# A change to a kernel

A Trainium2 kernel in raw Bass. Each change is traced through the code before it is run; then its result is given, and at the end why.

## The inputs

From the reference program:

~~~python
D_MODEL = 1024
BATCH = 1
SEQ = 2048
DEPTH = 2
N_META = 16
N_MIXERS = 2
N_CONV_LAYERS = (DEPTH + 1) // 2
N_GLA_LAYERS = DEPTH // 2
DN_ALPHA = (2 * DEPTH) ** 0.25
DN_BETA = (8 * DEPTH) ** -0.25
LN_EPS = 1e-5
RMS_EPS = 1e-6
CONV_CH = D_MODEL
CONV_TAPS = 31
CONV_IN = 3 * CONV_CH
GLA_HEADS = 4
GLA_DK = D_MODEL // 2
GLA_DV = D_MODEL
GLA_HK = GLA_DK // GLA_HEADS
GLA_HV = GLA_DV // GLA_HEADS
GLA_GATE_RANK = 16
GLA_TAU = 16.0
GLA_CHUNK = 64
GLA_IN = 2 * GLA_DK + 2 * GLA_DV + GLA_GATE_RANK
DEPTH_2 = 1
D_MIX = D_MODEL
D_ATTN = D_MIX // 2
D_POOL = D_MIX - D_ATTN
HEAD_DIM = 64
N_Q_HEADS = D_ATTN // HEAD_DIM
N_KV_HEADS = 2
Q_PER_KV = N_Q_HEADS // N_KV_HEADS
D_KV = N_KV_HEADS * HEAD_DIM
WINDOW = 128
BLOCK = 128
N_BUCKETS = 32
MAX_DISTANCE = 128
POOL_WINDOWS = (2, 4, 8, 16)
N_POOL_GROUPS = len(POOL_WINDOWS)
POOL_GROUP = D_POOL // N_POOL_GROUPS
D_IN = 2 * D_ATTN + 2 * D_KV + 2 * D_POOL
EPS = 1e-6
NEG = -1e30
_drawn_inputs = setup_inputs
def setup_inputs(seed=0):
    out = dict(first_inputs(seed))
    for name, value in second_inputs(seed + 1).items():
        if name != "x":
            out[name + "_2"] = value
    return out
def setup_inputs(seed=0):
    import zlib
    import numpy as np
    out = dict(_drawn_inputs(seed))
    spreads = {}
    factors = {'conv_b_in': 8.0,
     'conv_b_dw': 8.0,
     'conv_norm_g': 8.0,
     'conv_norm_b': 8.0,
     'conv_b_out': 2.975,
     'gla_b_a': 8.0,
     'gla_norm_g': 8.0,
     'attn_sink_2': 8.0}
    for name, (base, spread) in spreads.items():
        noise = np.random.default_rng([zlib.crc32(name.encode()), seed]).standard_normal(out[name].shape)
        drawn = base * np.exp(spread * noise) if base else spread * noise
        out[name] = __import__('jax').numpy.asarray(drawn.astype(out[name].dtype))
    for name, factor in factors.items():
        out[name] = (out[name] * factor).astype(out[name].dtype)
    return out
~~~

## The kernel

This version passes the check below. Parts that the changes do not touch are left out, as marked.

~~~python
from contextlib import ExitStack
import numpy as np
import concourse.bass as bass
from concourse import mybir
F32 = mybir.dt.float32
F16 = mybir.dt.float16
ACT = mybir.ActivationFunctionType
ALU = mybir.AluOpType
P = 128
D = 1024
KT = D // P
SEQ = 2048
# ... lines 13 to 26 left out
class Mem:
# ... lines 28 to 34 left out
    def sb(self, name, shape, dt=F32):
        return self.ctx.enter_context(self.nc.sbuf_tensor(f"{self.stage}_{name}", shape, dt))
    def ps(self, name, shape, dt=F32):
        return self.ctx.enter_context(self.nc.psum_tensor(f"{self.stage}_{name}", shape, dt))
    def sem(self, name):
        self.sems.append(self.nc.alloc_semaphore(name=f"{self.stage}_{name}"))
        return self.sems[-1]
class Ahead:
    def __init__(self, nc):
        self.nc, self.sem, self.count = nc, nc.alloc_semaphore(name="loaded_ahead"), 0
# ... lines 45 to 78 left out
GROUP = 4 * P
# ... lines 80 to 112 left out
def conv_layer(nc, ahead, out_w, next_loads, xT, conv_w, conv_prm, gate_z, rows_in, vecs, rows_out, C, H_hi, H_lo):
    g_dram, b_dram, bias_dram = vecs
    with ExitStack() as ctx:
        m = Mem(nc, ctx, "cv")
        G, A, Z = 0, 1, 2
# ... lines 118 to 122 left out
        R, R0 = 3, 5
# ... lines 124 to 157 left out
        ident = small[:, :]
# ... lines 159 to 334 left out
        with nc.Block() as block:
# ... lines 336 to 450 left out
            def _(act):
                nc.scalar.preload_act_table_set("silu_and_others")
                def split_w(j, s):
                    i = 3 * j + s
                    act.wait_ge(s_w[i % 2], 16 * (i // 2 + 1))
                    old = j - (3 if s == Z else 2)
# ... lines 457 to 713 left out
            def _(pool):
# ... lines 715 to 801 left out
                nc.gpsimd.affine_select(out=ident, in_=ident, compare_op=ALU.not_equal, fill=1.0, base=0,
                                        pattern=[[-1, P]], channel_multiplier=1).then_inc(s_id, 1)
# ... lines 804 to 912 left out
            def _(dve):
# ... lines 914 to 962 left out
                def out_w_lo(k):
# ... lines 964 to 974 left out
                    nc.vector.scalar_tensor_tensor(out=w_lo(k, c), in0=ws[:, k % 2, :], scalar=WS, in1=w_hi[:, k, :],
                                                   op0=ALU.mult, op1=ALU.subtract).then_inc(o_lo, 1)
                def variance(T):
                    dve.wait_ge(c_msq, T + 1)
                    nc.vector.tensor_tensor(spread_of(T), spread_of(T), mean_part(T), ALU.subtract).then_inc(c_var, 1)
# ... lines 980 to 985 left out
                def normed(T, ks):
# ... lines 987 to 990 left out
                    for i, k in enumerate(ks):
                        nc.vector.tensor_tensor(c_tile(T, k), c_tile(T, k), mean(T), ALU.subtract).then_inc(c_d, 1)
# ... lines 993 to 1034 left out
                def gated_low(T, k):
                    dve.wait_ge(c_hi, T * KT + k + 1)
                    nc.vector.tensor_tensor(c_half(T, k, 1), silu_at(T, k), c_half(T, k, 0), ALU.subtract).then_inc(c_lod, 1)
# ... lines 1038 to 1042 left out
                for s in range(NS + 2):
# ... lines 1044 to 1072 left out
                    if s >= 2:
                        n, at = n_of(s - 2), first_of(s - 2)
                        for h in range(2):
                            dve.wait_ge(s_th, 2 * (s - 2) + h + 1)
                            nc.vector.tensor_tensor(H_lo[:, 4 * h:4 * h + 4, at:at + n],
                                                    turned(s - 2, h).rearrange("p (k n) -> p k n", k=4)[:, :, 0:n],
                                                    H_hi[:, 4 * h:4 * h + 4, at:at + n], ALU.subtract).then_inc(s_tl, 1)
# ... lines 1080 to 1087 left out
def gla_out(nc, ahead, next_loads, rows_in, vecs, rows_out, pre_g, gs, early_w, front, M, H_hi, H_lo):
    g_dram, b_dram = vecs
    with ExitStack() as ctx:
# ... lines 1091 to 1101 left out
        ident, eps = m.sb("ident", [P, P]), m.sb("eps", [P, 2])
# ... lines 1103 to 1116 left out
        s_sq, s_sd2, s_rs2, s_hn = m.sem("h_sq_sum"), m.sem("rms_done"), m.sem("rrms_done"), m.sem("h_normed")
# ... lines 1118 to 1135 left out
        with nc.Block() as block:
            @block.sync
            def _(sp):
# ... lines 1139 to 1147 left out
                for buf, v in ((g_bc, g_dram), (b_bc, b_dram), (pg_bc, pre_g)):
                    sp.dma_start(buf[:, :], bass.AP(v.tensor, v.offset, [[0, P], [1, D]])).then_inc(s_vec, 16)
# ... lines 1150 to 1165 left out
            def _(pool):
                nc.gpsimd.memset(ident[:, :], 0.0).then_inc(s_id, 1)
                pool.wait_ge(s_id, 1)
                nc.gpsimd.affine_select(out=ident[:, :], in_=ident[:, :], compare_op=ALU.not_equal, fill=1.0, base=0,
                                        pattern=[[-1, P]], channel_multiplier=1).then_inc(s_id, 1)
# ... lines 1171 to 1179 left out
            def _(act):
# ... lines 1181 to 1194 left out
                def second_norm(s):
# ... lines 1196 to 1199 left out
                    nc.scalar.activation(hn[:, b], tile(s), ACT.Square, accum_out=s2[:, b, 0:1]).then_inc(s_sq, 1)
                    act.wait_ge(s_sq, s + 1)
# ... lines 1202 to 1255 left out
            def _(dve):
# ... lines 1257 to 1261 left out
                for h in range(2):
                    for k in range(KT):
# ... lines 1264 to 1269 left out
                        nc.vector.scalar_tensor_tensor(out=w_lo[:, k, half(h)], in0=w_in[:, k, half(h)],
                                                       scalar=gs[:, k % 2:k % 2 + 1], in1=w_hi[:, k, half(h)], op0=ALU.mult,
                                                       op1=ALU.subtract).then_inc(s_wl, 1)
# ... lines 1273 to 1298 left out
                def low(s):
                    for h in range(2):
                        dve.wait_ge(s_th, 2 * s + h + 1)
                        nc.vector.tensor_tensor(columns(H_lo, s, h), turned(s, h), columns(H_hi, s, h), ALU.subtract).then_inc(s_tl, 1)
                for s in range(NR + 2):
# ... lines 1304 to 1315 left out
                    if s == END - 1:
                        dve.wait_ge(s_kh, 1)
                        nc.vector.scalar_tensor_tensor(out=wkv[1][:, 0].rearrange("p k n -> p (k n)"), in0=attn_slot(M, 0), scalar=WS,
                                                       in1=wkv[0][:, 0].rearrange("p k n -> p (k n)"), op0=ALU.mult,
                                                       op1=ALU.subtract).then_inc(s_kl, 1)
GH = 4
DK = D // 2 // GH
DV = D // GH
TAU = 16.0
BLK = 32
NB = P // BLK
NG = 1 + SEQ // GROUP
NCH = 1 + SEQ // P
# ... lines 1329 to 1339 left out
def past(n):
    return None if isinstance(n, int) and n <= 0 else n
# ... lines 1342 to 1344 left out
def gla_first_loads(M, w_heads, w_a):
    src = [w_a[:, h * NPIECE:(h + 1) * NPIECE] for h in range(2)]
    src += [w_heads[0, :, q * NPIECE:(q + 1) * NPIECE] for q in range(PIECES)]
    return [(gla_slot(M, i), x) for i, x in enumerate(src)]
def gla_mix(nc, ahead, next_w, next_gain, bias_in, w_heads, w_gate, M, H_hi, H_lo):
    with ExitStack() as ctx:
        m = Mem(nc, ctx, "gm")
        wqk = [m.sb("wqk_hi", [P, KT, 2 * DK], F16), m.sb("wqk_lo", [P, KT, 2 * DK], F16)]
        wvr = [m.sb("wvr_hi", [P, KT, 2 * DV], F16), m.sb("wvr_lo", [P, KT, 2 * DV], F16)]
# ... lines 1354 to 1360 left out
        OM, OR, OL, OX = 0, 4 * NB, 8 * NB, 8 * NB + 4
        OI = [None, OX, OX + 8, OX + 20]
        NSM = OX + 36
        smd = m.sb("block_logs", [P, NSM])
        sme = m.sb("block_decays", [P, 3, NSM])
        q1, k1 = m.sb("q_rel", [P, 2, GROUP]), m.sb("k_rel", [P, 2, GROUP])
        qi, kd = m.sb("q_inter", [P, 2, GROUP]), m.sb("k_state", [P, 2, GROUP])
        first = m.sb("first_group", [P, 4, META])
# ... lines 1369 to 1379 stand in the diff
        loaded = ahead.count
        wa = [vr[:, s, :].bitcast(F16).rearrange("p (k n) -> p k n", k=KT) for s in (0, 1)]
        onehot, rel_bias, copies = bias_in
        oh, rb, vec = vr[0:33, 2, :], vr[0:33, 3, 0:HEADS], vr[0:HEADS, 4, :]
# ... lines 1384 to 1390 stand in the diff
        s_ww = [m.sem(f"w_loaded_wide{a}") for a in range(3)]
        WIDE_PIECES = 8
        s_c = m.sem("constants")
        s_a1p, s_a1 = m.sem("a1_psum"), m.sem("a1_done")
        s_lg, s_q, s_k = m.sem("logit_psum"), m.sem("q_psum"), m.sem("k_psum")
        s_x, s_ab, s_e, s_ln = m.sem("logit"), m.sem("abs"), m.sem("exp_abs"), m.sem("log1p")
        s_g, s_bm = m.sem("log_sigmoid"), m.sem("decay_rel")
        s_sc, s_sd = m.sem("scan"), m.sem("block_logs")
        s_se, s_eq, s_ek = m.sem("block_decays"), m.sem("exp_q"), m.sem("exp_k")
        s_q1, s_k1 = m.sem("q_rel"), m.sem("k_rel")
        s_kv = m.sem("group_ready")
# ... lines 1402 to 1417 stand in the diff
        LEAD = NCH - 13
        CHUNKS = [(hd, G, c, off, n) for hd in range(GH) for G in range(NG) for c, off, n in chunks(G)]
        def v_half(h, cc, n):
            return vr[0:n, cc % VSLOTS, 0:DV].bitcast(F16)[:, h * DV:(h + 1) * DV]
        def before_it(hd, G):
            return (hd - 1, 0) if G == 0 else (hd, G - 2) if G >= 3 else (hd - 1, G + 2)
        def chunks_done(hd, G):
            return hd * NCH + 4 * G + 1
        def buf(x, i, G, w):
            return x[:, G % 2, 0:w] if G else first[:, i, 0:w]
        def decays(G):
            return sme[:, G % 2 if G else 2, :]
        def projections_before(R):
            hd, c = R[0], R[2]
# ... lines 1432 to 1436 left out
        def slots():
            for i in range(len(CHUNKS) + LEAD):
                R = CHUNKS[i - LEAD] if i >= LEAD else None
                V = CHUNKS[i] if i < len(CHUNKS) else None
                yield projections_before(R) if R else [(0, i)] if i < 2 else [], R, V
        def next_pieces(R):
            hd, c = R[0], R[2]
# ... lines 1444 to 1446 left out
        LATE = (GH - 1) * NCH + NCH - 5
        def oT_bank(cc):
            return p_ot if cc < LATE else p_vr[cc % 2][:, 0:2 * P]
        def mixed(hd, c, n):
            T, u = (c - 1) // 4, (c - 1) % 4
            c0, w = group_cols(T) if c else (0, META)
            tiles = M.bitcast(F16).rearrange("p (k l) -> p k l", l=2 * L)
# ... lines 1454 to 1466 left out
        with nc.Block() as block:
            @block.sync
            def _(sp):
# ... lines 1470 to 1490 left out
                sp.wait_ge(s_k, GH * NG)
                sp.wait_ge(s_vr, GH * NCH)
                ahead.load(sp, w_out_room(H_hi), w_out_rows(next_w))
            @block.gpsimd
            def _(pool):
                nc.gpsimd.memset(ident[:, :], 0.0).then_inc(s_c, 1)
# ... lines 1497 to 1509 stand in the diff
                    bl = w // nb
                    blocks = lambda x: x.rearrange("p (i n) -> p i n", n=bl)
                    free = past(chunks_done(*before_it(hd, G)))
                    e = decays(G)
                    pool.wait_ge(s_se, g + 1)
                    if G:
                        pool.wait_ge(s_q1, Q(hd, G))
                        if free is not None:
                            pool.wait_ge(s_o, ROWS(free))
                        nc.gpsimd.tensor_tensor(blocks(buf(qi, 2, G, w)), blocks(buf(q1, 0, G, w)), spread(e[:, OM:OM + nb], bl),
                                                ALU.mult).then_inc(s_kv, 1)
                    pool.wait_ge(s_k1, g + 1)
                    if free is not None:
                        pool.wait_ge(s_kt, free)
                    nc.gpsimd.tensor_tensor(blocks(buf(kd, 3, G, w)), blocks(buf(k1, 1, G, w)), spread(e[:, OR:OR + nb], bl),
                                            ALU.mult).then_inc(s_kv, 1)
# ... lines 1526 to 1532 stand in the diff
                            for c in range(4):
# ... lines 1534 to 1546 stand in the diff
            def _(act):
                nc.scalar.preload_act_table_set("natural_log_exp_and_others")
                act.wait_ge(ahead.sem, loaded)
                def split(hd, qs):
                    for q in qs:
                        if not (isinstance(hd, int) and hd == 0):
# ... lines 1553 to 1556 left out
                        if (v := past(hd * NG)) is not None:
                            act.wait_ge(s_k, v)
                        if q >= QK_PIECES and (v := past(hd * NCH)) is not None:
# ... lines 1560 to 1563 left out
                nc.scalar.activation(vec, p_o[0:HEADS, :], ACT.Copy).then_inc(s_bs, 1)
                act.wait_ge(s_c, NCONST + 2)
                for c in range(NG):
# ... lines 1567 to 1569 left out
                    else:
                        r = slice(32 * (c - 1), 32 * c)
                        nc.scalar.activation(a1[r, :], (p_k, p_q)[c % 2][r, :], ACT.Copy, scale=1.0 / WS).then_inc(s_a1, 1)
                def gate(hd, G):
# ... lines 1574 to 1576 left out
                    if (v := past(g)) is not None:
                        act.wait_ge(s_k1, v)
                    if (v := past(Q(hd, max(G - 1, 0)))) is not None:
# ... lines 1580 to 1599 left out
                def evac(hd, c, n):
# ... lines 1601 to 1606 left out
                    if (v := past(cc + 1 - VSLOTS)) is not None:
                        act.wait_ge(s_ds, v)
                        if ROWS(v):
                            act.wait_ge(s_og, ROWS(v))
                    nc.scalar.activation(v_half(0, cc, n), pv[0:n, 0:DV], ACT.Copy, scale=1.0 / WS).then_inc(s_v, 1)
                    if c:
                        nc.scalar.activation(rs, pv[0:n, DV:2 * DV], ACT.Exp, scale=-1.0 / WS).then_inc(s_re, 1)
                        act.wait_ge(s_re, ROW(hd, c))
                        nc.scalar.activation(rs, rs, ACT.Ln, bias=one[0:n, :]).then_inc(s_rl, 1)
                        act.wait_ge(s_rl, ROW(hd, c))
                        nc.scalar.activation(rs, rs, ACT.Exp, scale=-1.0).then_inc(s_rg, 1)
                def store_hi(hd, c, n):
                    act.wait_ge(s_ot, ROW(hd, c))
                    hi = mixed(hd, c, n)[0]
                    nc.scalar.activation(hi, oT_bank(hd * NCH + c).rearrange("p (j n) -> p j n", j=2)[:, :, 0:n], ACT.Copy).then_inc(s_hi, 1)
                def squares(hd, G, c, off, n):
                    row = ROW(hd, c)
                    act.wait_ge(s_o, row)
                    if row > 1:
                        act.wait_ge(s_og, row - 1)
                        act.wait_ge(s_ot, row - 1)
                    nc.scalar.activation(og[0:n, :], p_o[0:n, 0:DV], ACT.Square, accum_out=ss[0:n, 0:1]).then_inc(s_sq, 1)
                    act.wait_ge(s_sq, row)
                    nc.scalar.activation(ss[0:n, 1:2], ss[0:n, 0:1], ACT.Ln, scale=1.0 / (DV * AS * AS), bias=eps[0:n, :]).then_inc(s_l2, 1)
                    act.wait_ge(s_l2, row)
                    nc.scalar.activation(ss[0:n, 2:3], ss[0:n, 1:2], ACT.Exp, scale=-0.5).then_inc(s_rst, 1)
                for i, (before, R, V) in enumerate(slots()):
                    for group in before:
                        gate(*group)
                    if R and i > LEAD:
                        hd, G, c, off, n = CHUNKS[i - LEAD - 1]
# ... lines 1638 to 1647 left out
            def _(pe):
                def tokens(G, off=0, n=None):
                    c0 = 0 if G == 0 else META + (G - 1) * GROUP + off
                    n = (META if G == 0 else GROUP) if n is None else n
                    return slice(c0, c0 + n), n
                for G in range(NG):
# ... lines 1654 to 1663 left out
                    if G == 1:
                        pe.wait_ge(s_bl, 32)
                        nc.tensor.matmul(p_o[0:HEADS, :], rb, oh, start=True, stop=True).then_inc(s_bp, 1)
                def project(hd, G):
# ... lines 1668 to 1671 left out
                    if (v := past(g)) is not None:
# ... lines 1673 to 1678 left out
                    pe.wait_ge(s_wl, 2 + hd * PIECES + QK_PIECES)
                    both = (p_q, slice(0, DK), s_q1, s_q, past(Q(hd, G - 1))), (p_k, slice(DK, 2 * DK), s_k1, s_k, past(g))
                    for bank, cols, free, done, v in both if G else both[1:]:
                        if v is not None:
                            pe.wait_ge(free, v)
                        for k in range(KT):
# ... lines 1685 to 1691 stand in the diff
                    cc = hd * NCH + c
                    if (v := past(cc - 1)) is not None:
                        pe.wait_ge(s_vl, v)
                        if ROWS(v):
# ... lines 1696 to 1703 stand in the diff
                def scores(hd, G, c, off, n):
# ... lines 1705 to 1720 stand in the diff
                    pe.wait_ge(s_S, cc + 1)
                    if cc == LATE:
                        pe.wait_ge(s_vl, GH * NCH)
                        pe.wait_ge(s_rs, GH * (NCH - 1))
                    if cc >= LATE + 2:
                        pe.wait_ge(s_lo, ROW(hd, c) - 2)
                    for j in range(2):
                        mm = nc.tensor.transpose(oT_bank(cc)[:, j * P:j * P + n], og[0:n, j * P:(j + 1) * P], ident[0:n, 0:n])
                    mm.then_inc(s_ot, 1)
                def outputs(hd, G, c, off, n):
                    cc, w = hd * NCH + c, META if G == 0 else GROUP
                    v_ = [v_half(h, cc, n) for h in range(2)]
                    pe.wait_ge(s_vl, cc + 1)
                    if c:
                        pe.wait_ge(s_S, cc)
                        if (v := past(ROW(hd, c) - 1)) is not None:
# ... lines 1737 to 1743 stand in the diff
                        pe.wait_ge(s_S, v)
                        if cc <= LATE and ROWS(v):
                            pe.wait_ge(s_lo, ROWS(v))
                            pe.wait_ge(s_hi, ROWS(v))
                    three_pass(nc, p_s[:, 0:DV], kdn[0][0:n, :], kdn[1][0:n, :], *v_, True, True).then_inc(s_ds, 1)
                for i, (before, R, V) in enumerate(slots()):
                    for group in before:
                        project(*group)
                    old = None
                    if R:
                        scores(*R)
                        if i > LEAD:
# ... lines 1756 to 1764 stand in the diff
                        old()
                transpose_o(GH - 1, NCH - 1, P)
            @block.vector
            def _(dve):
                dve.wait_ge(ahead.sem, loaded)
                for h in range(2):
# ... lines 1771 to 1773 left out
                    nc.vector.scalar_tensor_tensor(out=wa[1][:, 4 * h:4 * h + 4, :].rearrange("p k n -> p (k n)"),
                                                   in0=gla_slot(M, h), scalar=WS,
                                                   in1=wa[0][:, 4 * h:4 * h + 4, :].rearrange("p k n -> p (k n)"),
                                                   op0=ALU.mult, op1=ALU.subtract).then_inc(s_wl, 1)
                def split(hd, qs):
                    for q in qs:
                        hi, lo = piece(q)
# ... lines 1781 to 1786 stand in the diff
                    g = hd * NG + G
                    w, nb = (META, 1) if G == 0 else (GROUP, 4 * NB)
                    bl = w // nb
                    blocks = lambda x: x.rearrange("p (i n) -> p i n", n=bl)
                    x, l = xg[:, 0:w], lg[:, 0:w]
                    dve.wait_ge(s_ln, g + 1)
                    nc.vector.scalar_tensor_tensor(out=x, in0=x, scalar=0.0, in1=l, op0=ALU.min,
                                                   op1=ALU.subtract).then_inc(s_g, 1)
# ... lines 1795 to 1797 left out
                    for c, off, n in chunks(G):
                        nc.vector.tensor_tensor_scan(bc[:, off:off + n], xg[:, off:off + n],
# ... lines 1800 to 1802 left out
                    mid = bb[:, :, bl // 2 - 1:bl // 2]
                    dve.wait_ge(s_sc, hd * NCH + chunks(G)[-1][0] + 1)
                    nc.vector.tensor_tensor(blocks(x), bb, spread(mid.rearrange("p i a -> p (i a)"), bl),
                                            ALU.subtract).then_inc(s_bm, 1)
                    if (v := past(g)) is not None:
# ... lines 1808 to 1815 left out
                    nc.vector.tensor_tensor(view(OR, nb).rearrange("p (c j) -> p c j", c=nch), spread(last, bpc), mids,
                                            ALU.subtract).then_inc(s_sd, 1)
                    nc.vector.tensor_copy(view(OL, nch), last).then_inc(s_sd, 1)
                    if G:
                        for I in (1, 2, 3):
                            mi = mids[:, :, I:I + 1].rearrange("p c a -> p (c a)")
                            nc.vector.tensor_tensor(view(OI[I], 4 * (I + 1)).rearrange("p (c j) -> p c j", c=4),
                                                    spread(mi, I + 1), mids[:, :, 0:I + 1], ALU.subtract).then_inc(s_sd, 1)
                    both = ((p_q, buf(q1, 0, G, w), l, (s_q, s_eq), Q(hd, G), AS * DK ** -0.5 / WS, s_q1),
                            (p_k, buf(k1, 1, G, w), x, (s_k, s_ek), g + 1, 1.0 / WS, s_k1))
                    for psum, out, e, ready, count, scale, done in both if G else both[1:]:
                        dve.wait_ge(ready[0], count)
# ... lines 1828 to 1834 stand in the diff
                def store_lo(hd, c, n):
                    dve.wait_ge(s_hi, ROW(hd, c))
                    hi, lo = mixed(hd, c, n)
                    nc.vector.tensor_tensor(lo, oT_bank(hd * NCH + c).rearrange("p (j n) -> p j n", j=2)[:, :, 0:n], hi,
                                            ALU.subtract).then_inc(s_lo, 1)
# ... lines 1840 to 1860 stand in the diff
                    if c:
                        dve.wait_ge(s_re, ROW(hd, c))
                    nc.vector.scalar_tensor_tensor(out=v_half(1, cc, n), in0=p_vr[cc % 2][0:n, 0:DV], scalar=1.0 / WS,
                                                   in1=v_half(0, cc, n), op0=ALU.mult, op1=ALU.subtract).then_inc(s_vl, 1)
                def gate_r(hd, c, n):
                    cc = hd * NCH + c
                    rs = vr[0:n, cc % VSLOTS, DV:2 * DV]
                    dve.wait_ge(s_rg, ROW(hd, c))
                    nc.vector.scalar_tensor_tensor(out=rs, in0=p_vr[cc % 2][0:n, DV:2 * DV], scalar=1.0 / (WS * AS), in1=rs,
                                                   op0=ALU.mult, op1=ALU.mult).then_inc(s_rs, 1)
                def state(hd, G, c, off, n):
                    cc = hd * NCH + c
                    dve.wait_ge(s_ds, cc + 1)
                    if (v := past(ROW(hd, c))) is not None:
                        dve.wait_ge(s_o, v)
                    if c == 0:
                        nc.vector.tensor_copy(S[:, :], p_s[:, 0:DV]).then_inc(s_S, 1)
# ... lines 1878 to 1880 left out
                    nc.vector.scalar_tensor_tensor(out=S[:, :], in0=S[:, :], scalar=decays(G)[:, e:e + 1],
                                                   in1=p_s[:, 0:DV], op0=ALU.mult, op1=ALU.add).then_inc(s_S, 1)
                    dve.wait_ge(s_rst, ROW(hd, c))
                    dve.wait_ge(s_rs, ROW(hd, c))
                    nc.vector.scalar_tensor_tensor(out=og[0:n, :], in0=p_o[0:n, 0:DV], scalar=ss[0:n, 2:3],
                                                   in1=vr[0:n, cc % VSLOTS, DV:2 * DV], op0=ALU.mult,
                                                   op1=ALU.mult).then_inc(s_og, 1)
                for i, (before, R, V) in enumerate(slots()):
                    for group in before:
                        gate(*group)
                    if R:
                        rows(*R)
                        if i > LEAD:
                            hd, G, c, off, n = CHUNKS[i - LEAD - 1]
# ... lines 1895 to 1931 left out
def attn_mix(nc, ahead, next_w, w_tiles, sink, copies, early_w, front, M, H_hi, H_lo):
    with ExitStack() as ctx:
# ... lines 1934 to 1943 left out
        sb = m.sb("probs", [P, 3, 2, BAND + 1])
# ... lines 1945 to 1947 left out
        ident = m.sb("ident", [P, P])
# ... lines 1949 to 1954 left out
        p_s, p_t = m.ps("p_scores", [P, 2, 512]), m.ps("p_probsT", [P, 2, 512])
        p_ot = [m.ps(f"p_oT{b}", [P, 512]) for b in range(2)]
        s_w = [m.sem("w_loaded0"), m.sem("w_loaded1")]
        s_wh, s_wl = m.sem("w_hi_done"), m.sem("w_lo_done")
        s_in, s_c = m.sem("small_loaded"), m.sem("constants")
# ... lines 1960 to 1963 left out
        s_vh, s_vl = m.sem("v_hi_done"), m.sem("v_lo_done")
        s_q, s_g, s_qe, s_ql = m.sem("q_psum"), m.sem("gate_psum"), m.sem("qT_hi_done"), m.sem("qT_lo_done")
        s_ge, s_gl, s_gs, s_sg = m.sem("gate_exp"), m.sem("gate_log"), m.sem("gate_sigmoid"), m.sem("gate_silu")
        s_og, s_hi, s_lo = m.sem("gated"), m.sem("mixed_hi"), m.sem("mixed_lo")
# ... lines 1968 to 1971 left out
        NCONST = 3
# ... lines 1973 to 1986 left out
        with nc.Block() as block:
# ... lines 1988 to 2003 left out
            def _(pool):
                nc.gpsimd.memset(ident[:, :], 0.0).then_inc(s_c, 1)
                nc.gpsimd.memset(one[:, :], 1.0).then_inc(s_c, 1)
                pool.wait_ge(s_c, 2)
                nc.gpsimd.affine_select(out=ident[:, :], in_=ident[:, :], compare_op=ALU.not_equal, fill=1.0, base=0,
                                        pattern=[[-1, P]], channel_multiplier=1).then_inc(s_c, 1)
# ... lines 2010 to 2014 left out
                def store_lo(g):
                    hi, lo = mixed(g)
                    pool.wait_ge(s_hi, g + 1)
                    nc.gpsimd.tensor_tensor(lo, og[:, :], hi, ALU.subtract).then_inc(s_lo, 1)
# ... lines 2019 to 2024 left out
            def _(act):
                nc.scalar.preload_act_table_set("natural_log_exp_and_others")
                def split(i, h, buf):
# ... lines 2028 to 2031 left out
                    nc.scalar.activation(set_piece(buf, h), staged(i, h), ACT.Copy, scale=WS).then_inc(s_wh, 1)
# ... lines 2033 to 2042 left out
                act.wait_ge(s_c, NCONST)
# ... lines 2044 to 2048 left out
                def gate(g):
                    par = g % 2
                    act.wait_ge(s_g, g + 1)
                    if g >= 2:
                        act.wait_ge(s_og, g - 1)
# ... lines 2054 to 2072 left out
                def store_hi(g):
                    act.wait_ge(s_og, g + 1)
# ... lines 2075 to 2101 left out
            def _(pe):
# ... lines 2103 to 2109 left out
                for T in range(NBLK // 4):
                    if T >= 2:
                        pe.wait_ge(s_vl, T - 1)
# ... lines 2113 to 2132 left out
                pe.wait_ge(s_c, NCONST)
                pe.wait_ge(s_vl, NBLK // 4)
# ... lines 2135 to 2156 left out
                def outputs(U):
# ... lines 2158 to 2160 left out
                    if u == 0 and g >= 2:
                        pe.wait_ge(s_og, g - 1)
# ... lines 2163 to 2200 left out
            def _(dve):
                def split(i, h, hi, lo):
                    dve.wait_ge(s_wh, 2 * i + h)
                    nc.vector.scalar_tensor_tensor(out=set_piece(lo, h), in0=staged(i, h), scalar=WS, in1=set_piece(hi, h),
                                                   op0=ALU.mult, op1=ALU.subtract).then_inc(s_wl, 1)
                def k_lo(T):
                    k = slice(T * GROUP, (T + 1) * GROUP)
                    dve.wait_ge(s_kh, T + 1)
                    nc.vector.scalar_tensor_tensor(out=kT[1][:, k], in0=k_bank(T), scalar=1.0 / WS, in1=kT[0][:, k], op0=ALU.mult,
                                                   op1=ALU.subtract).then_inc(s_kl, 1)
# ... lines 2211 to 2218 left out
                nc.vector.memset(p_s[:, :, BAND:BAND + 1], 0.0).then_inc(s_zero, 1)
# ... lines 2220 to 2222 left out
                for T in range(NBLK // 4):
                    dve.wait_ge(s_vh, T + 1)
                    nc.vector.scalar_tensor_tensor(out=v_block(1, T), in0=p_t[:, T % 2, :], scalar=1.0 / WS, in1=v_block(0, T),
                                                   op0=ALU.mult, op1=ALU.subtract).then_inc(s_vl, 1)
                def q_lo(g):
# ... lines 2228 to 2230 left out
                    nc.vector.scalar_tensor_tensor(out=qT[1][:, g % 2, :], in0=p_q, scalar=HD ** -0.5, in1=qT[0][:, g % 2, :],
                                                   op0=ALU.mult, op1=ALU.subtract).then_inc(s_ql, 1)
                q_lo(0)
                dve.wait_ge(s_bias, 16)
                def probs_lo(U):
# ... lines 2236 to 2238 left out
                    for h in range(2):
                        dve.wait_ge(s_pe, 2 * U + h + 1)
                        nc.vector.scalar_tensor_tensor(out=pts[1][:, U % 2, h, 0:nk * P], in0=p_t[:, h, 0:nk * P], scalar=WS,
                                                       in1=pts[0][:, U % 2, h, 0:nk * P], op0=ALU.mult, op1=ALU.subtract).then_inc(s_pl, 1)
# ... lines 2243 to 2247 left out
                def biased(U):
# ... lines 2249 to 2257 left out
                    nc.vector.scalar_tensor_tensor(out=sb[:, U % 3, :, 0:wd], in0=p_s[:, :, c0:c0 + wd], scalar=-1.0 / WS,
                                                   in1=bias[:, 2 * p:2 * p + 2, c0:c0 + wd], op0=ALU.mult,
                                                   op1=ALU.subtract).then_inc(s_ad, 1)
# ... lines 2261 to 2271 left out
                def gated(g):
# ... lines 2273 to 2277 left out
                    nc.vector.scalar_tensor_tensor(out=og[:, :], in0=p_ot[g % 2][:, :], scalar=1.0 / WS, in1=sg[:, g % 2, :],
                                                   op0=ALU.mult, op1=ALU.mult).then_inc(s_og, 1)
                for U in range(NU + 4):
# ... lines 2281 to 2293 left out
                    if U < NU:
                        if U in (NU - 12, NU - 10):
                            h = (U - (NU - 12)) // 2
                            dve.wait_ge(s_uh, h + 1)
                            nc.vector.scalar_tensor_tensor(out=pool_piece(wu[1], h), in0=attn_slot(M, 4 + h), scalar=WS,
                                                           in1=pool_piece(wu[0], h), op0=ALU.mult, op1=ALU.subtract).then_inc(s_ul, 1)
# ... lines 2300 to 2317 left out
def pool_final(nc, ahead, w_pool_in, pool_w, pool_scale, edges, w_out, post_g, rows_in, rows_out, early_w, front, M, H_hi, H_lo):
    G = len(WINDOWS)
# ... lines 2320 to 2322 left out
    with ExitStack() as ctx:
# ... lines 2324 to 2347 left out
        s_in, s_c, s_ps = m.sem("small_loaded"), m.sem("constants"), m.sem("scale_done")
        s_u, s_ue, s_g = m.sem("u_psum"), m.sem("u_done"), m.sem("gate_psum")
        s_ge, s_gl, s_gs, s_sg = m.sem("gate_exp"), m.sem("gate_log"), m.sem("gate_sigmoid"), m.sem("gate_silu")
        s_y, s_og, s_hi, s_lo = m.sem("y_psum"), m.sem("gated"), m.sem("mixed_hi"), m.sem("mixed_lo")
# ... lines 2352 to 2738 left out
~~~

## The check

Each version is built for the chip and then run in the instruction-level simulator with its race detector on. The run must end, and the outputs must be finite and agree with the reference within bounds. A version can fail by a data race, a semaphore race, a deadlock, NaN or inf, wrong values, a read of memory that it has not written, or a refusal by the build. The simulator fills memory that was never written with NaN and refuses most reads of bytes that still belong to an earlier tile. The race detector takes semaphore waits and drains, with what follows from them, as order. Queue order serves between TensorE's matmuls and transposes, except in the row-tile case below; on another engine it does not order a compute instruction's write after an earlier compute instruction's read, whatever the distance. It also counts as data races, when nothing orders them, two engines on one PSUM bank and 32-partition quadrant, reads included; two matmuls from different row tiles of one tiling mode into one bank and quadrant; and two Pool instructions in which different Q7 cores both read or both write the same 16 partitions, the cores being counted from each operand's start partition. A wait on an engine's compute instruction covers its earlier compute instructions. Most reads of SBUF or PSUM bytes last written under another tensor's name are refused, padding included.

## Change 1, to the kernel above

~~~diff
--- before.py
+++ after.py
@@ -1369,11 +1369,12 @@
         kv = [None] + [m.sb(f"k_block{I}", [P, 2, 4, (I + 1) * BLK]) for I in (1, 2, 3)]
         vr = m.sb("v_r", [P, VSLOTS, 2 * DV])
         S = m.sb("state", [P, DV])
+        att32 = m.sb("att_masked", [P, P])
         att = [m.sb("attT_hi", [P, P], F16), m.sb("attT_lo", [P, P], F16)]
         kdn = [m.sb("k_rows_hi", [P, P], F16), m.sb("k_rows_lo", [P, P], F16)]
         og = m.sb("gated", [P, DV])
         ss = m.sb("o_stats", [P, 3])
-        mask = m.sb("mask", [P, P])
+        mask = m.sb("mask", [P, P], F16)
         ident = m.sb("ident", [P, P])
         cst = m.sb("consts", [P, 3])
         zero, one, eps = cst[:, 0:1], cst[:, 1:2], cst[:, 2:3]
@@ -1384,7 +1385,7 @@
         p_q, p_k, p_lg = m.ps("q", [P, 512]), m.ps("k", [P, 512]), m.ps("logit", [P, 512])
         p_vr = [m.ps(f"vr{b}", [P, 512]) for b in range(2)]
         p_at, p_o, p_s = m.ps("att", [P, 512]), m.ps("o", [P, 512]), m.ps("state_part", [P, 512])
-        p_kd, p_ot = p_at[:, P:2 * P], p_s[:, DV:2 * DV]
+        p_kd, p_ot, p_att = p_at[:, P:2 * P], p_s[:, DV:2 * DV], p_o[:, DV:DV + P]
         s_w = [m.sem("w_loaded_even"), m.sem("w_loaded_odd")]
         s_wh, s_wl, s_wg = m.sem("w_hi_done"), m.sem("w_lo_done"), m.sem("gate_w_loaded")
         s_ah = m.sem("first_w_hi_done")
@@ -1402,16 +1403,16 @@
         s_vr, s_v, s_re, s_rl, s_rg, s_rs = (m.sem("vr_psum"), m.sem("v_done"), m.sem("r_exp"), m.sem("r_log"),
                                              m.sem("r_sigmoid"), m.sem("r_silu"))
         s_at, s_kt, s_am, s_kdn = m.sem("att_psum"), m.sem("kdT_psum"), m.sem("att_masked"), m.sem("kd_rows")
-        s_vl, s_aml, s_amk, s_kdl = m.sem("v_lo_done"), m.sem("att_lo"), m.sem("att_lo_masked"), m.sem("kd_rows_lo")
+        s_vl, s_kdl, s_az = m.sem("v_lo_done"), m.sem("kd_rows_lo"), m.sem("att_psum_zero")
+        s_att, s_ath, s_atl = m.sem("att_turned"), m.sem("att_hi_done"), m.sem("att_lo_done")
         s_o, s_ds, s_S = m.sem("o_psum"), m.sem("dS_psum"), m.sem("state_done")
         s_sq, s_l2, s_rst, s_og = m.sem("o_squares"), m.sem("o_log"), m.sem("o_rstd"), m.sem("gated")
         s_ot, s_hi, s_lo = m.sem("oT_psum"), m.sem("mixed_hi"), m.sem("mixed_lo")
         s_bl, s_bp, s_bs, s_bo = m.sem("bias_loaded"), m.sem("bias_psum"), m.sem("bias_rows"), m.sem("bias_copied")
-        NCONST = 7
+        NCONST = 5
         AS = 16.0
         SD = lambda hd, G: hd * (2 + 6 * (NG - 1)) + 2 + 6 * G
         KV = lambda hd, G: hd * (1 + 5 * (NG - 1)) + 1 + 5 * G
-        AM = lambda hd, c: hd * NB * (NCH - 1) + NB * c
         Q = lambda hd, G: hd * (NG - 1) + G
         ROW = lambda hd, c: hd * (NCH - 1) + c
         ROWS = lambda chunks: chunks - (chunks + NCH - 1) // NCH
@@ -1497,13 +1498,11 @@
                 nc.gpsimd.memset(mask[:, :], 1.0).then_inc(s_c, 1)
                 for i, v in enumerate((0.0, 1.0, RMS_EPS)):
                     nc.gpsimd.memset(cst[:, i:i + 1], v).then_inc(s_c, 1)
-                for a in att:
-                    nc.gpsimd.memset(a[:, :], 0.0).then_inc(s_c, 1)
-                pool.wait_ge(s_c, 7)
+                pool.wait_ge(s_c, NCONST)
                 nc.gpsimd.affine_select(out=ident[:, :], in_=ident[:, :], compare_op=ALU.not_equal, fill=1.0, base=0,
                                         pattern=[[-1, P]], channel_multiplier=1).then_inc(s_c, 1)
                 nc.gpsimd.affine_select(out=mask[:, :], in_=mask[:, :], compare_op=ALU.is_ge, fill=0.0, base=0,
-                                        pattern=[[1, P]], channel_multiplier=-1).then_inc(s_c, 1)
+                                        pattern=[[-1, P]], channel_multiplier=1).then_inc(s_c, 1)
                 def group(hd, G):
                     g = hd * NG + G
                     w, nb = (META, 1) if G == 0 else (GROUP, 4 * NB)
@@ -1526,7 +1525,7 @@
                     if G:
                         b = G % 2
                         if free is not None:
-                            pool.wait_ge(s_at, ROWS(free))
+                            pool.wait_ge(s_at, NB * ROWS(free))
                         for I in (1, 2, 3):
                             dec = e[:, OI[I]:OI[I] + 4 * (I + 1)].rearrange("p (c j) -> p c j", j=I + 1)
                             src = k1[:, b, :].rearrange("p (c j n) -> p c j n", c=4, n=BLK)
@@ -1534,13 +1533,7 @@
                                 i = nc.gpsimd.tensor_tensor(kv[I][:, b, c, :].rearrange("p (j n) -> p j n", n=BLK),
                                                             src[:, c, 0:I + 1, :], spread(dec[:, c, :], BLK), ALU.mult)
                             i.then_inc(s_kv, 1)
-                def masked_lo(hd, c):
-                    pool.wait_ge(s_aml, AM(hd, c))
-                    nc.gpsimd.affine_select(out=att[1][:, :], in_=att[1][:, :], compare_op=ALU.is_ge, fill=0.0, base=0,
-                                            pattern=[[1, P]], channel_multiplier=-1).then_inc(s_amk, 1)
                 for before, R, V in slots():
-                    if R and R[2]:
-                        masked_lo(R[0], R[2])
                     for hd, G in before:
                         group(hd, G)
             @block.scalar
@@ -1685,7 +1678,7 @@
                             mm = three_pass(nc, bank[:, 0:n], wqk[0][:, k, cols], wqk[1][:, k, cols], H_hi[:, k, tk],
                                             H_lo[:, k, tk], k == 0, k == KT - 1)
                         mm.then_inc(done, 1)
-                def project_vr(hd, G, c, off, n, between=None):
+                def project_vr(hd, G, c, off, n, between):
                     tk, _ = tokens(G, off, n)
                     if c == 0:
                         pe.wait_ge(s_wl, 2 + (hd + 1) * PIECES)
@@ -1696,8 +1689,8 @@
                             pe.wait_ge(s_rs, ROWS(v))
                     cols = slice(0, 2 * DV if c else DV)
                     for k in range(KT):
-                        if k == KT // 2 and between:
-                            between()
+                        for work in between if k == KT // 2 else []:
+                            work()
                         mm = three_pass(nc, p_vr[cc % 2][0:n, cols], H_hi[:, k, tk], H_lo[:, k, tk], wvr[0][:, k, cols],
                                         wvr[1][:, k, cols], k == 0, k == KT - 1)
                     mm.then_inc(s_vr, 1)
@@ -1705,16 +1698,23 @@
                     cc, bl, w = hd * NCH + c, min(n, BLK), META if G == 0 else GROUP
                     pe.wait_ge(s_kv, KV(hd, G))
                     if cc:
-                        if AM(hd, max(c - 1, 0)):
-                            pe.wait_ge(s_aml, AM(hd, max(c - 1, 0)))
                         pe.wait_ge(s_kdl, cc)
+                    if c == 1 and hd == 0:
+                        pe.wait_ge(s_az, 1)
+                    if (v := ROW(hd, max(c - 1, 0))):
+                        pe.wait_ge(s_am, v)
                     for I in range(n // bl if c else 0):
                         keys = kv[I][:, G % 2, (c - 1) % 4, :] if I else buf(k1, 1, G, w)[:, off:off + bl]
-                        mm = nc.tensor.matmul(p_at[0:(I + 1) * bl, I * bl:(I + 1) * bl], keys,
-                                              buf(q1, 0, G, w)[:, off + I * bl:off + (I + 1) * bl], start=True, stop=True)
-                    if c:
-                        mm.then_inc(s_at, 1)
+                        nc.tensor.matmul(p_at[I * bl:(I + 1) * bl, 0:(I + 1) * bl],
+                                         buf(q1, 0, G, w)[:, off + I * bl:off + (I + 1) * bl], keys, start=True,
+                                         stop=True).then_inc(s_at, 1)
                     nc.tensor.transpose(p_kd[0:n, :], buf(kd, 3, G, w)[:, off:off + n], ident[:, :]).then_inc(s_kt, 1)
+                def transpose_att(hd, c):
+                    pe.wait_ge(s_am, ROW(hd, c))
+                    if (v := past(ROW(hd, c) - 1)) is not None:
+                        pe.wait_ge(s_og, v)
+                        pe.wait_ge(s_sq, v)
+                    nc.tensor.transpose(p_att, att32[:, :], ident[:, :]).then_inc(s_att, 1)
                 def transpose_o(hd, c, n):
                     cc = hd * NCH + c
                     pe.wait_ge(s_og, ROW(hd, c))
@@ -1737,7 +1737,7 @@
                             pe.wait_ge(s_og, v)
                             pe.wait_ge(s_sq, v)
                         nc.tensor.matmul(p_o[0:n, 0:DV], buf(qi, 2, G, w)[:, off:off + n], S[:, :], start=True, stop=False)
-                        pe.wait_ge(s_amk, ROW(hd, c))
+                        pe.wait_ge(s_atl, ROW(hd, c))
                         three_pass(nc, p_o[:, 0:DV], att[0][0:n, :], att[1][0:n, :], *v_, False, True).then_inc(s_o, 1)
                     pe.wait_ge(s_kdl, cc + 1)
                     if (v := past(cc)) is not None:
@@ -1756,9 +1756,15 @@
                             hd, G, c, off, n = CHUNKS[i - LEAD - 1]
                             if c:
                                 old = lambda: transpose_o(hd, c, n)
+                    turn = [lambda: transpose_att(R[0], R[2])] if R and R[2] else []
+                    if old and V:
+                        turn.append(old)
                     if V:
                         hd2, G2, c2, off2, n2 = V
-                        project_vr(hd2, G2, c2, off2, n2, old)
+                        project_vr(hd2, G2, c2, off2, n2, turn)
+                    else:
+                        for work in turn:
+                            work()
                     if R:
                         outputs(*R)
                     if old and not V:
@@ -1781,6 +1787,7 @@
                         dve.wait_ge(s_wh, hd * PIECES + q + 1)
                         nc.vector.scalar_tensor_tensor(out=lo, in0=staged(hd, q), scalar=WS, in1=hi, op0=ALU.mult,
                                                        op1=ALU.subtract).then_inc(s_wl, 1)
+                nc.vector.memset(p_at[:, 0:P], 0.0).then_inc(s_az, 1)
                 split(0, range(PIECES))
                 dve.wait_ge(s_c, NCONST + 2)
                 def gate(hd, G):
@@ -1828,7 +1835,7 @@
                         dve.wait_ge(ready[1], count)
                         if (v := past(chunks_done(*before_it(hd, G)))) is not None:
                             if G:
-                                dve.wait_ge(s_at, ROWS(v))
+                                dve.wait_ge(s_at, NB * ROWS(v))
                             dve.wait_ge(s_kv, KV(*before_it(hd, G)))
                         nc.vector.scalar_tensor_tensor(out=out, in0=psum[:, 0:w], scalar=scale, in1=e,
                                                        op0=ALU.mult, op1=ALU.mult).then_inc(done, 1)
@@ -1840,21 +1847,22 @@
                 def rows(hd, G, c, off, n):
                     cc, bl = hd * NCH + c, min(n, BLK)
                     if c:
-                        dve.wait_ge(s_at, ROW(hd, c))
+                        dve.wait_ge(s_at, NB * ROW(hd, c))
                     dve.wait_ge(s_kt, cc + 1)
                     if c and (v := past(ROW(hd, c) - 1)) is not None:
                         dve.wait_ge(s_o, v)
-                    parts = [(slice(0, (I + 1) * bl), slice(I * bl, (I + 1) * bl)) for I in range(n // bl if c else 0)]
-                    for r, t in parts:
-                        nc.vector.tensor_tensor(att[0][r, t], p_at[r, t], mask[r, t], ALU.mult).then_inc(s_am, 1)
+                    if c:
+                        nc.vector.tensor_tensor(att32[:, :], p_at[:, 0:P], mask[:, :], ALU.mult).then_inc(s_am, 1)
                     if (v := past(cc)) is not None:
                         dve.wait_ge(s_ds, v)
                     nc.vector.tensor_copy(kdn[0][0:n, :], p_kd[0:n, :]).then_inc(s_kdn, 1)
-                    for I, (r, t) in enumerate(parts):
-                        dve.wait_ge(s_am, AM(hd, c - 1) + I + 1)
-                        nc.vector.tensor_tensor(att[1][r, t], p_at[r, t], att[0][r, t], ALU.subtract).then_inc(s_aml, 1)
                     dve.wait_ge(s_kdn, cc + 1)
                     nc.vector.tensor_tensor(kdn[1][0:n, :], p_kd[0:n, :], kdn[0][0:n, :], ALU.subtract).then_inc(s_kdl, 1)
+                    if c:
+                        dve.wait_ge(s_att, ROW(hd, c))
+                        nc.vector.tensor_copy(att[0][:, :], p_att).then_inc(s_ath, 1)
+                        dve.wait_ge(s_ath, ROW(hd, c))
+                        nc.vector.tensor_tensor(att[1][:, :], p_att, att[0][:, :], ALU.subtract).then_inc(s_atl, 1)
                 def v_lo(hd, c, n):
                     cc = hd * NCH + c
                     dve.wait_ge(s_v, cc + 1)
~~~

### Trace

1. The diff, in order.
- Buffers: `att32` [P, P] fp32 is new; `mask` becomes F16.
- PSUM: `p_att = p_o[:, DV:DV + P]`, columns 256 to 383 of the `p_o` bank.
- Semaphores: `s_aml`, `s_amk` and `AM` go; `s_az`, `s_att`, `s_ath`, `s_atl` come; `NCONST` goes from 7 to 5.
- Pool: the `att` memsets and `masked_lo` go; the mask triangle is flipped; the `s_at` wait is scaled by `NB`.
- PE: `project_vr` takes a list `between`; `scores` writes query rows by key columns; `transpose_att` is new; `outputs` waits on `s_atl`; the loop builds `turn`.
- DVE: a memset of `p_at[:, 0:P]`; `s_at` waits scaled by `NB`; `rows` rewritten.

2. Constants. The increments are one for `ident`, one for `mask` and three for `cst`, so 5, and the two selects make 7. `pool.wait_ge(s_c, NCONST)` and the waits on `NCONST + 2` agree. Are the dropped `att` memsets needed? `nc.vector.tensor_copy(att[0][:, :], p_att)` and the subtract write all of both tiles before `s_atl`, so no unwritten bytes are read. The F16 mask holds 0 and 1 exactly, and GpSimd touches only SBUF here.

3. Mask sense. Rows are now queries: `p_at[I * bl:(I + 1) * bl, 0:(I + 1) * bl]` has q as the stationary operand. The pattern `[[-1, P]]` with multiplier 1 keeps p - j >= 0, so key <= query. The transpose then gives keys by queries, which is what `three_pass(nc, p_o[:, 0:DV], att[0][0:n, :], ...)` takes. Values are right.

4. Unwritten upper blocks of `p_at`. The masked multiply reads all 128 x 128, while the matmuls write only the lower block triangle. `nc.vector.memset(p_at[:, 0:P], 0.0)` fills the rest under the same tensor name, and 0 times 0 is finite. Later matmuls with `start=True` clear bits, not data, by the Trainium skill's PSUM page. Is the memset ordered against the c = 0 transpose into `p_kd`, in the same bank? That transpose waits `s_kv`, Pool's product waits `s_k1`, and DVE increments `s_k1` after the memset, so the chain covers it. The c = 1 case also has `pe.wait_ge(s_az, 1)`.

5. Score matmuls. Outputs start at partitions 0, 32, 64 and 96 with M = 32, one column tile each, and all have K = 128, so there is one row tile. They increment `s_at` four times per chunk with c > 0, and NB = 128/32 = 4. `dve.wait_ge(s_at, NB * ROW(hd, c))` gives 4 at the first row, 36 at row 9 and 256 at row 64. The scaled waits in `group` and `gate` match.

6. Reuse of the `p_at` bank. Before the next scores, PE waits `s_kdl, cc` and `s_am` at the previous row, so the DVE readers of that bank are finished. For c = 0 of hd = 1 the count is ROW(1, 0) = 16, the last row of head 0. This closes.

7. `att32` and `att` reuse. `rows` of a later chunk waits `s_o` at ROW - 1. That comes from PE after its transpose read `att32` and its products read `att`, so both overwrites are ordered.

8. The closure list. `turn` holds a lambda over `R`, run in the same trip; `old` is appended only if `V`, and otherwise runs after `outputs`. Each runs once. The lambdas see the current `hd, c, n`, because the unpack precedes them.

9. Can `transpose_att` wait on itself? It needs `s_am` at this row, which `rows` gives before its `s_att` wait, and `s_og`, `s_sq` at ROW - 1. Whether DVE's `state` of the previous chunk comes before `rows` of this one stands in the left-out tail of the DVE loop; nothing printed shows a cycle. For the first row ROW - 1 = 0, so that pair of waits is absent.

10. The `p_o` bank at the first real chunk. NCH = 17 and LEAD = 4, so slot i = 5 has R = (0, 1, 1, 0, 128) and V = CHUNKS[5]. PE order: `scores`; `project_vr` up to k = 4; `transpose_att`, writing `p_att` and raising `s_att` to 1; `old` is absent because chunk 0 has c = 0; k = 4 to 7 of `project_vr`, with no wait; then `outputs`.
DVE order after `s_att` = 1: `tensor_copy(att[0], p_att)` raises `s_ath`, then the subtract reads `p_att` again and raises `s_atl` to 1. Both read the `p_o` bank over all four quadrants.

11. What does PE wait for before it writes `p_o` again? `outputs` has `pe.wait_ge(s_vl, cc + 1)`, i.e. 2; `pe.wait_ge(s_S, cc)`, i.e. 1; and `s_og`, `s_sq` only if ROW - 1 > 0. Next comes `nc.tensor.matmul(p_o[0:n, 0:DV], buf(qi, 2, G, w)[:, off:off + n], S[:, :], start=True, stop=False)`. Only after it stands `pe.wait_ge(s_atl, ROW(hd, c))`. So the state-term matmul is issued ahead of the one wait that covers the DVE reads of `p_att`.

12. Does another wait cover them? `s_vl` = 2 comes from `v_lo` of chunk 1, which as V belongs to slot 1, four slots before these reads. `s_S` = 1 comes from `state` of chunk 0. Could that `state` be queued behind `rows` of chunk 1? Its call is left out. In that ordering the wait would cover slot 5, but the next row would fail otherwise: `transpose_att` for c = 2 waits `s_og` = 1, which `state` of chunk 1 raises, while `rows` of chunk 2 would sit ahead of it waiting on `s_att` = 2. Both orderings therefore fail. With `state(*R)` in its own slot, which fits `state` taking a whole CHUNKS tuple, nothing covers the reads.

13. A middle trip, row 9 of head 0: before the matmul PE waits `s_og`, `s_sq` at 8, `s_S` at 9 and `s_vl` at 10. `transpose_o` of row 8 adds `s_og` 8 and `s_S` 9. All refer to the previous chunk or earlier. `s_lo` is waited only further down, before the `p_s` product. In the last slots, where `V` is None, `transpose_att` is followed directly by `outputs`, which is tighter still.

14. Do disjoint columns save it? The matmul writes columns 0 to 255 and DVE reads 256 to 383, so no bytes overlap and the values would stand. The Trainium skill's PSUM page, however, says TensorE writing while VectorE reads one bank and quadrant collides even at disjoint columns, and the check counts that as a data race. Same allocation `p_o`, same 2 KiB bank, same partitions 0 to 127.

15. Remaining accesses to that bank. ACT's Square waits `s_o`, which follows `s_atl`; the next `transpose_att` waits `s_og` and `s_sq`. These are ordered. The only gap is between the DVE `p_att` reads and the state-term matmul.

16. Weighing. Counts, mask, initial values and reuse all close. The uncovered pair is met at the first chunk with c = 1, and every such chunk repeats it. The hidden placement of `state` leaves a small chance of a hang instead. The forecast is a data race on the `p_o` bank between the PE matmul into `p_o[0:n, 0:DV]` and the DVE reads of `p_att`.

Verdict before the run: it fails with a data race (chance of passing: 5 in 100).

### Result

The version failed with a data race.

~~~text
PsumBankConflict: PSUM bank conflict (core 0): DVE READ(gm_o) and the earlier PE WRITE(gm_o) both use PSUM bank 6, partitions 0-31, and nothing orders them: the earlier instruction is PE instruction #4321 and engine DVE is only synchronized with PE instructions through #4308.
Prior Instruction I-11009 :  PE Matmult wait:S[gm_state_done]>=1 out=[dt.float32@gm_o_set:[[512, 128], [1, 256]]] in=[dt.float32@gm_state_set:[[256, 128], [1, 256]], dt.float32@gm_q_inter_set+512:[[1024, 128], [1, 128]]] start_tensor_calc=True stop_tensor_calc=False tile_size=(128, 128) tile_position=(0, 0) 
Current Instruction I-15661 : DVE TensorCopy wait:S[gm_att_turned]>=1 out=[dt.float16@gm_attT_hi_set:[[128, 128], [1, 128]]] in=[dt.float32@gm_o_set+256:[[512, 128], [1, 128]]]  update:S[gm_att_hi_done]++1
~~~

## Trying a fix

Step 11 found it: PE #4321, waiting on `gm_state_done` >= 1, is the state-term matmul; the DVE TensorCopy reading `gm_o_set+256` fills `att[0]`. DVE knows PE only through #4308, likely the turn. The `s_atl` wait must precede that matmul, covering both DVE reads.

~~~diff
--- before.py
+++ after.py
@@ -1737,6 +1737,6 @@
                             pe.wait_ge(s_og, v)
                             pe.wait_ge(s_sq, v)
+                        pe.wait_ge(s_atl, ROW(hd, c))
                         nc.tensor.matmul(p_o[0:n, 0:DV], buf(qi, 2, G, w)[:, off:off + n], S[:, :], start=True, stop=False)
-                        pe.wait_ge(s_atl, ROW(hd, c))
                         three_pass(nc, p_o[:, 0:DV], att[0][0:n, :], att[1][0:n, :], *v_, False, True).then_inc(s_o, 1)
                     pe.wait_ge(s_kdl, cc + 1)
~~~

Both DVE reads of `p_att` finish before `s_atl` reaches the row, so the matmul can no longer meet them. No count or space changes. `rows` needs only `s_att`, raised earlier in PE's order, and the same wait already stood one line later, so no new cycle arises. The remaining risk is a second fault hidden in the mask, the zeroed blocks or the left-out DVE and ACT lines. Chance of passing: 88 in 100.

The patched version passed the check.

The run confirms that moving the `s_atl` wait closes the reported fault and that no hidden fault or hang follows; the patched version was not run on a chip. The patch cures the fault and keeps the whole change. It gives up the overlap of the state-term matmul with the DVE reads of `p_att`. One wording is false: "`rows` needs only `s_att`". It also waits on `s_at`, `s_kt`, `s_o` and `s_ds`, all raised before this matmul. The message bears out that #4308 is the turn: the copy waits on `gm_att_turned` >= 1, and if each `three_pass` issues three matmuls, the twelve of `k` = 4 to 7 fill #4309 to #4320.

## Why change 1 failed

The columns are disjoint, but the check's rule on one PSUM bank and quadrant decides. Before the change the late wait, on `s_amk`, was enough: the score reads were in `p_at`, and only `three_pass` needed `att`. A chip is exposed too (not run): the Trainium skill's PSUM page reports `PSUM_COLLISION` and mostly wrong reads, at disjoint columns too, when the accesses overlap in time.

The trace in hindsight. The forecast before the first run was right. Step 11 decided it, and step 14 supplied the bank rule. One sentence of step 13 is false: `s_vl` at 10 does not refer to the previous chunk or earlier, since `v_lo` of chunk 9 itself raises it, as V in an earlier slot (step 12 has this right for chunk 1). The conclusion stands, because that `v_lo` does not follow the reads of `p_att`.

Step 12 rests on the left-out tail of the DVE loop for where `state` and `v_lo` are called. The message settles it: the matmul's wait on `gm_state_done` >= 1 did not order the DVE read. Step 9's doubt about a hang is settled by the patched version, which moves one wait only; step 16's small chance of a hang falls with it. The recounts hold: LEAD = 4, slot 5 holds chunk 1, and `NB * ROW` gives 4, 36 and 256.

To carry over. When a change places a second tensor in spare columns of a PSUM bank, check that every access by another engine to any column of that bank, in the quadrants that a read of the new tensor touches, is ordered before or after that read; a wait placed just before the consumer of the copied data may come one matmul too late.
